# A change to a kernel

A Trainium2 kernel in Tile. Each change is traced through the code before it is run; then its result is given, and at the end why.

## The inputs

From the reference program:

~~~python
D_MODEL = 2048
BATCH = 1
SEQ = 256
DEPTH = 1
H_A = 8
KV_A = 2
HPG_A = H_A // KV_A
HD_A = 128
L_CMP = 32
STRIDE_CMP = 16
L_SEL = 64
N_SEL = 8
WIN_A = 512
H_B = 8
KV_B = 2
HPG_B = H_B // KV_B
HD_B = 64
WIN_B = 128
H_C = 4
HD_C = 128
BLK_C = 256
TOPK_C = 3
Q_BLOCK = 128
GATHER_CHUNK = 64
N_GROUPS = 4
EXP_PER_GROUP = 8
N_EXPERTS = N_GROUPS * EXP_PER_GROUP
D_EXPERT = 256
TOPK_EXPERT = 2
LN_EPS = 1e-5
NEG_INF = -1e30
Q_A_W = H_A * HD_A
KV_A_W = 3 * 2 * KV_A * HD_A
GATE_A_W = 3 * H_A
Q_B_W = H_B * HD_B
KV_B_W = KV_B * HD_B
C_W = H_C * HD_C
MERGE_W = 3 * D_MODEL
IN_WIDTHS = (Q_A_W, KV_A_W, GATE_A_W, Q_B_W, KV_B_W, KV_B_W, C_W, C_W, C_W, MERGE_W)
D_IN = sum(IN_WIDTHS)
kernel_name = 'hybrid_nsa_swa_moba_hmoe'
~~~

The reference program's inputs, by name, type and shape:

~~~text
x: float32 [1, 256, 2048]
w_in: float32 [1, 2048, 11032]
nsa_cmp_pos: float32 [1, 2, 32, 128]
nsa_cmp_w: float32 [1, 2, 32, 128, 128]
sink_b: float32 [1, 8]
w_br_a: float32 [1, 1024, 2048]
w_br_b: float32 [1, 512, 2048]
w_br_c: float32 [1, 512, 2048]
w_out: float32 [1, 2048, 2048]
ln1_g: float32 [1, 2048]
ln1_b: float32 [1, 2048]
w_group: float32 [1, 2048, 4]
b_group: float32 [1, 4]
w_router: float32 [1, 2048, 32]
b_router: float32 [1, 32]
w_gate: float32 [1, 32, 2048, 256]
w_up: float32 [1, 32, 2048, 256]
w_down: float32 [1, 32, 256, 2048]
ln2_g: float32 [1, 2048]
ln2_b: float32 [1, 2048]
~~~

## The kernel

This version passes the check below. Parts that the changes do not touch are left out, as marked.

~~~python
import math
from contextlib import ExitStack
import concourse.bass as bass
import concourse.tile as tile
from concourse import mybir
from concourse.masks import make_identity
from concourse._compat import with_exitstack
F32 = mybir.dt.float32
F32R = mybir.dt.float32r
I32 = mybir.dt.int32
AF = mybir.ActivationFunctionType
ALU = mybir.AluOpType
AX = mybir.AxisListType
PSUM = bass.MemoryType.PSUM
P = 128
T = 256
NB = 2
D = 2048
KD = D // P
# ... lines 20 to 22 left out
BIG = 1.0e30
EPS = 1e-5
ALPHA = 2.0 ** 0.25
NE = 32
DE = 256
CAP = 32
NQ = NE // 4
MAX_EXT = 15
IF_AT = 5
KC = 8
LAST = ((0, 512), (512, 512), (1024, 512), (1536, 256), (1792, 256))
V_SLC, V_WIN, V_B, V_C, V_G = 0, 256, 512, 640, 1152
@with_exitstack
def hybrid_layer(ctx, tc, ins, out, taps=None):
    nc = tc.nc
    ve, sc, pe, gp = nc.vector, nc.scalar, nc.tensor, nc.gpsimd
# ... lines 39 to 41 left out
    cst = ctx.enter_context(tc.tile_pool(name="cst", bufs=1, side="left"))
    ident = cst.tile([P, P], F32, name="ident")
    make_identity(nc, ident)
    def const(shape, nm, dt=F32):
        return cst.tile([P, *shape], dt, name=nm)
    def iota(alloc, nm, shape, pattern, base, mult):
        t = alloc(shape, nm)
        gp.iota(t, pattern=pattern, base=base, channel_multiplier=mult, allow_small_or_imprecise_dtypes=True)
# ... lines 50 to 62 left out
    psb = psb_stack.enter_context(tc.tile_pool(name="psb", bufs=1, space=PSUM, reuse_waits="tile"))
# ... lines 64 to 66 left out
    zp = z_stack.enter_context(tc.tile_pool(name="zp", bufs=1, side="right", reuse_waits="tile"))
    def psum_mm(name):
        return psa.tile([P, 512], F32, tag="mm", bufs=4, name=name)
    def split(hi, lo, src):
        sc.copy(out=hi, in_=src)
        ve.tensor_tensor(out=lo, in0=src, in1=hi.bitcast(F32), op=ALU.subtract)
    def load_chunk(src, shape, name):
        raw = w_pool.tile([P, *shape], F32, tag="raw", bufs=3, name=f"raw_{name}")
        nc.sync.dma_start(out=raw, in_=src)
# ... lines 76 to 79 left out
    def split_chunk(src, a, b, name, parts=1):
        raw = load_chunk(src, [a, b], name)
        wh, wl = halves(a, b, name)
        for i in range(0, a, a // parts):
            c = slice(i, i + a // parts)
# ... lines 85 to 98 left out
    for i, tag in ((2, "oh"), (3, "ol")):
        pair = o_pool.tile([P, 2, KD, P], F32R, tag=tag, name=f"z{i}hl")
        zfirst.append((pair[:, 0], pair[:, 1]))
    def load_x(k0, k1, cuts=1):
        raw = xg.tile([P, k1 - k0, T], F32, tag="gm", bufs=6, name=f"raw_x{k0}")
        n = (k1 - k0) // cuts
        for c in range(cuts):
            def part(c=c):
                s, d = slice(k0 + c * n, k0 + c * n + n), slice(c * n, c * n + n)
                nc.sync.dma_start(out=raw[:, d, :], in_=ins["xT"][:, s, :])
                split(xh[:, s, :], xl[:, s, :], raw[:, d, :])
            yield part
    def load_z(blocks, k0, k1):
        n = k1 - k0
        raw = w_pool.tile([P, len(blocks), n, P], F32, tag="raw", bufs=3, name=f"raw_z{blocks[0]}_{k0}")
        for j, i in enumerate(blocks):
            def part(j=j, i=i):
                nc.sync.dma_start(out=raw[:, j], in_=ins["wz"][i][:, k0:k1])
                for q in range(0, n, 4):
                    c = slice(k0 + q, k0 + q + 4)
# ... lines 119 to 134 left out
    nc.sync.dma_start(out=pos_sb, in_=ins["pos"])
    sink_bc = zp.tile([P, 8], F32, name="sink_bc")
    nc.sync.dma_start(out=sink_bc, in_=ins["sink"].partition_broadcast(P))
    dist = zp.tile([P, 2, P], F32, name="dist")
    gp.iota(dist, pattern=[[-P, 2], [-1, P]], base=P, channel_multiplier=1, allow_small_or_imprecise_dtypes=True)
    mask = zp.tile([P, 2, P], F32, name="mask")
    gp.memset(mask, 0.0)
    gp.affine_select(out=mask[:, 0, :], in_=mask[:, 0, :], pattern=[[1, P]], compare_op=ALU.is_gt,
                     fill=-BIG, base=0, channel_multiplier=-1)
    gp.affine_select(out=mask[:, 1, :], in_=mask[:, 1, :], pattern=[[-1, P]], compare_op=ALU.is_ge,
                     fill=-BIG, base=0, channel_multiplier=1)
# ... lines 146 to 148 left out
    gp.iota(distc, pattern=[[P, 2], [-16, 15]], base=-31, channel_multiplier=1, allow_small_or_imprecise_dtypes=True)
    ve.tensor_scalar(out=okc, in0=distc, scalar1=0.0, scalar2=None, op0=ALU.is_ge)
    ve.tensor_scalar(out=maskc, in0=okc, scalar1=1.0, scalar2=BIG, op0=ALU.subtract, op1=ALU.mult)
    sel_k = zp.tile([P, 30], F32, name="sel_k")
    sel_v = zp.tile([P, 2, 4, 32], F32, name="sel_v")
    gp.memset(sel_k, 0.0)
    gp.memset(sel_v, 0.0)
    for par in range(2):
        gp.affine_select(out=sel_k, in_=sel_k, pattern=[[-1, 30]], compare_op=ALU.not_equal, fill=1.0,
                         base=-32 * par, channel_multiplier=1)
        for g in range(2):
            gp.affine_select(out=sel_v[:, g], in_=sel_v[:, g], pattern=[[0, 4], [-1, 32]], compare_op=ALU.not_equal,
                             fill=1.0, base=-(64 + 32 * par + 15 * g), channel_multiplier=1)
# ... lines 162 to 164 left out
    def project(dst, scale=1.0):
# ... lines 166 to 169 left out
        else:
            wh, wl = split_chunk(ins["wz"][i], KD, P, f"z{i}", 4 if i < NF + 2 else 1)
# ... lines 172 to 175 left out
        sc.activation(out=part, in_=ps[:, T:2 * T], func=AF.Copy, scale=scale)
        ve.scalar_tensor_tensor(out=dst, in0=ps[:, :T], scalar=scale, in1=part, op0=ALU.mult, op1=ALU.add)
    def zt(nm, nblk, tag=None, bufs=1):
# ... lines 179 to 181 left out
    gp.memset(cin_all[:, :, :, 30:32], 0.0)
    for kv in range(2):
# ... lines 184 to 186 left out
        src = cin_all[:, kv]
        for g in range(2):
            win = t[:, g, :].rearrange("p (n l) -> p l n", l=16)
            for h in range(2):
                ve.tensor_tensor(
                    out=src[:, 16 * h:16 * h + 16, 15 * g:15 * g + 15], in0=win[:, :, h:h + 15],
                    in1=pos_sb[:, kv, 16 * h:16 * h + 16].unsqueeze(2).to_broadcast([P, 16, 15]), op=ALU.add)
        cin.append(src)
    psc = psb.tile([P, 512], F32, tag="o", bufs=1, name="pscmp")
    def cmp_chunk(c):
        raw = load_chunk(ins["cmpw"][c], [2, 8, P], f"cw{c}")
# ... lines 198 to 228 left out
    ve.tensor_copy(out=csum, in_=psc[:, 0:P])
# ... lines 230 to 235 left out
    ve.tensor_copy(out=kcmp.rearrange("p g n -> p (g n)"), in_=psk[:, 0:30])
    ve.tensor_copy(out=vcmp.rearrange("p g d -> p (g d)"), in_=psk[:, P:3 * P])
    vs = zp.tile([P, NB, NVT * NV], F32, tag="vs", name="vs")
    def project_tok(evac, src, ncol, name, ah=xh, al=xl, k0=0, nk=KD, cuts=1, parts=1):
        w = ncol // cuts
        pss = [[psum_mm(f"ps{name}_{tb}_{h}")[:, 0:w] for tb in range(NB)] for h in range(cuts)]
        for c in range(nk // 4):
            wh, wl = split_chunk(src[c], 4, ncol, f"{name}_{c}", parts)
            for h in range(cuts):
                cols = slice(h * w, h * w + w)
                for tb in range(NB):
                    t = slice(tb * P, tb * P + P)
                    for k4 in range(4):
                        k = k0 + 4 * c + k4
                        for j, (a, b) in enumerate(((ah, wh), (ah, wl), (al, wh))):
# ... lines 251 to 255 left out
    for n in range(NVT):
        project_tok(lambda tb, p_: sc.copy(out=vs[:, tb, n * NV:(n + 1) * NV], in_=p_), ins["wv"][n], NV, f"v{n}")
    ge = zp.tile([P, NB, 8, 3], F32, name="ge")
    glog = vs[:, :, V_G:V_G + 24].rearrange("p b (h c) -> p b h c", c=3)
    ve.tensor_scalar(out=ge, in0=glog, scalar1=-80.0, scalar2=None, op0=ALU.max)
    sc.activation(out=ge, in_=ge, func=AF.Exp, scale=-1.0)
    ve.tensor_scalar(out=ge, in0=ge, scalar1=1.0, scalar2=None, op0=ALU.add)
# ... lines 263 to 266 left out
    def after(first, ins_, why):
        tc.add_manual_dep(ins_.ins, first.ins.name,
                          mybir.DependencyInfo(mybir.DependencyClass.NoSync, mybir.DependencyReason.DATA), reason=why)
    def later(fn):
        pending.append(fn)
    def run_pending(tr):
        fns = pending[:]
        pending.clear()
        for fn in fns:
            first = fn()
            if tr is not None:
                after(tr, first, "output products go behind the next transposes")
# ... lines 279 to 284 left out
    def attn_probs(name, ps, bias, bias0, sink=None, gate=None):
        s = zp.tile([P, 3 * P], F32, tag="sprob", bufs=3, name=f"s_{name}")
        st = zp.tile([P, 8], F32, tag="sstat", bufs=4, name=f"st_{name}")
        init = -3.0e38 if sink is None else sink
        ve.tensor_tensor_reduce(out=s[:, 0:P], in0=ps[:, 0:P], in1=bias0, scale=1.0, scalar=init,
                                op0=ALU.add, op1=ALU.max, accum_out=st[:, 0:1])
        ve.tensor_tensor_reduce(out=s[:, P:3 * P], in0=ps[:, P:3 * P], in1=bias, scale=1.0, scalar=init,
                                op0=ALU.add, op1=ALU.max, accum_out=st[:, 1:2])
        ve.tensor_scalar(out=st[:, 2:4], in0=st[:, 0:2], scalar1=-1.0, scalar2=None, op0=ALU.mult)
        sc.activation(out=s[:, 0:P], in_=s[:, 0:P], func=AF.Exp, bias=st[:, 2:3], accum_out=st[:, 4:5])
        last_exp[0] = sc.activation(out=s[:, P:3 * P], in_=s[:, P:3 * P], func=AF.Exp, bias=st[:, 3:4],
                                    accum_out=st[:, 5:6])
        if sink is not None:
            last_exp[0] = sc.activation(out=st[:, 6:8], in_=st[:, 2:4], func=AF.Exp, bias=sink)
            ve.tensor_tensor(out=st[:, 4:6], in0=st[:, 4:6], in1=st[:, 6:8], op=ALU.add)
        if gate is not None:
            ve.tensor_tensor(out=st[:, 4:6], in0=st[:, 4:6], in1=gate, op=ALU.mult)
        ve.reciprocal(out=st[:, 4:6], in_=st[:, 4:6])
        ve.tensor_scalar(out=s[:, 0:P], in0=s[:, 0:P], scalar1=st[:, 4:5], scalar2=None, op0=ALU.mult)
        ve.tensor_scalar(out=s[:, P:3 * P], in0=s[:, P:3 * P], scalar1=st[:, 5:6], scalar2=None, op0=ALU.mult)
        pt = psb.tile([P, 512], F32, tag="t", bufs=1, name=f"pt_{name}")
        for j in range(3):
            tr = pe.transpose(pt[:, j * P:(j + 1) * P], s[:, j * P:(j + 1) * P], ident)
        pT = zp.tile([P, 3 * P], F32, tag="pT", bufs=3, name=f"pT_{name}")
        sc.copy(out=pT, in_=pt[:, 0:3 * P])
        run_pending(tr)
        return pT
    def attn_out(po, pT, v0, v1, start, stop):
        first = pe.matmul(po[:, 0:2 * P], v0, pT[:, 0:2 * P], start=start, stop=False)
        pe.matmul(po[:, P:2 * P], v1, pT[:, 2 * P:3 * P], start=False, stop=stop)
        return first
    def evac_o(po, p0, p1, chunk):
        sc.copy(out=oh_[p0:p1, chunk, :], in_=po[p0:p1, :T])
        ve.tensor_tensor(out=ol_[p0:p1, chunk, :], in0=po[p0:p1, :T],
                         in1=oh_[p0:p1, chunk, :].bitcast(F32), op=ALU.subtract)
    def cmp_probs(i, q):
        g = i // 4
        ps = psb.tile([P, 512], F32, tag="s", bufs=2, name=f"psc{i}")
        pv = ps[:, 0:30].rearrange("p (b n) -> p b n", b=2)
        for tb in range(NB):
# ... lines 325 to 327 left out
        ve.scalar_tensor_tensor(out=s, in0=distc, scalar=-(2.0 ** -(i + 1)), in1=pv, op0=ALU.mult, op1=ALU.add)
        ve.tensor_tensor(out=s, in0=s, in1=maskc, op=ALU.add)
        ve.tensor_reduce(out=mx, in_=s, axis=AX.X, op=ALU.max)
        ve.tensor_tensor(out=s, in0=s, in1=mx.unsqueeze(2).to_broadcast([P, 2, 15]), op=ALU.subtract)
        last_exp[0] = sc.activation(out=s, in_=s, func=AF.Exp)
        ve.tensor_reduce(out=mx, in_=s, axis=AX.X, op=ALU.add)
        ve.tensor_tensor(out=mx, in0=mx, in1=ge[:, :, i, 0], op=ALU.mult)
        ve.reciprocal(out=mx, in_=mx)
        ve.tensor_tensor(out=s, in0=s, in1=okc, op=ALU.mult)
        ve.tensor_tensor(out=s, in0=s, in1=mx.unsqueeze(2).to_broadcast([P, 2, 15]), op=ALU.mult)
        pt = psb.tile([P, 512], F32, tag="t", bufs=1, name=f"ptc{i}")
        for tb in range(NB):
            tr = pe.transpose(pt[0:15, tb * P:(tb + 1) * P], s[:, tb, :], ident)
        cT = zp.tile([P, T], F32, tag="cT", bufs=2, name=f"cT{i}")
        sc.copy(out=cT[0:15, :], in_=pt[0:15, 0:T])
        run_pending(tr)
        return cT
    for i in range(8):
# ... lines 346 to 357 left out
        bias = zp.tile([P, 2, P], F32, tag="bias", bufs=2, name=f"bias{i}")
        ve.scalar_tensor_tensor(out=bias[:, 1, :], in0=dist[:, 1, :], scalar=-slope, in1=mask[:, 1, :],
                                op0=ALU.mult, op1=ALU.add)
        ve.tensor_scalar(out=bias[:, 0, :], in0=dist[:, 0, :], scalar1=-slope, scalar2=None, op0=ALU.mult)
        bf = bias.rearrange("p a b -> p (a b)")
        b0 = bias[:, 1, :]
# ... lines 364 to 369 left out
        for br, (kt, vo) in enumerate(((kslc, V_SLC), (kwin, V_WIN))):
            nm = f"a{br}_{i}"
            pT = attn_probs(nm, *attn_scores((nm, qa[:, 0], kt[:, g])), bf, b0, gate=ge[:, :, i, br + 1])
            def branch_out(i=i, br=br, pT=pT, c0=vo + g * P, po=po):
                first = attn_out(po[0], pT, vs[:, 0, c0:c0 + P], vs[:, 1, c0:c0 + P], False, br == 1)
                if br == 1:
                    evac_o(po[0], 0, P, i)
                return first
            later(branch_out)
        if i < 4:
            both = []
            for h, gb_ in ((i, 0), (i + 4, 64)):
                both.append((f"b{h}", qbs[i][gb_:gb_ + 64], kb[gb_:gb_ + 64, 0]))
            pTs = []
            for h, ps in zip((i, i + 4), attn_scores(*both)):
                biasw = zp.tile([P, 2, P], F32, tag="biasw", bufs=2, name=f"biasw{h}")
                ve.scalar_tensor_tensor(out=biasw, in0=dist, scalar=-(2.0 ** -(h + 1)), in1=mask, op0=ALU.mult, op1=ALU.add)
                pTs.append(attn_probs(f"b{h}", ps, biasw.rearrange("p a b -> p (a b)"), b0 if h == i else biasw[:, 1, :],
                                      sink=sink_bc[:, h:h + 1]))
            def b_out(i=i, pTs=pTs):
                po = psb.tile([P, 512], F32, tag="o", bufs=1, name=f"pob{i}")
                first = None
                for c, n, blk, p in ((0, 2 * P, 0, 0), (P, P, 1, 2 * P)):
                    for j, pT in enumerate(pTs):
                        c0 = V_B + 64 * j
                        op = pe.matmul(po[64 * j:64 * j + 64, c:c + n], vs[:, blk, c0:c0 + 64], pT[:, p:p + n],
                                       start=(blk == 0), stop=(blk == 1))
                        first = first or op
                evac_o(po, 0, P, 8 + i)
                return first
            later(b_out)
        if i % 2 == 1:
            pT = attn_probs(f"c{i}", *attn_scores((f"c{i}", qm[:, 0], km[:, 0])), bf, b0)
            def c_out(i=i, c=i // 2, pT=pT):
                po = psb.tile([P, 512], F32, tag="o", bufs=1, name=f"poc{i}")
                c0 = V_C + c * P
                first = attn_out(po, pT, vs[:, 0, c0:c0 + P], vs[:, 1, c0:c0 + P], True, True)
                evac_o(po, 0, P, 12 + c)
                return first
# ... lines 409 to 415 left out
    gp.memset(ones, 1.0)
    ln1 = const([512], "ln1")
    gp.memset(ln1, 0.0)
    for j, nm in enumerate(("ln1_g", "ln1_b")):
        nc.sync.dma_start(out=ln1[4 * j:4 * j + 4, :], in_=ins[nm].rearrange("o (n f) -> (o n) f", n=4))
    nc.sync.dma_start(out=rbias, in_=ins["br"].partition_broadcast(P))
    nc.sync.dma_start(out=g1T, in_=ins["ln1_gT"])
    nc.sync.dma_start(out=b1T, in_=ins["ln1_bT"])
    psc_stack = ExitStack()
    psc = psc_stack.enter_context(tc.tile_pool(name="psc", bufs=1, space=PSUM, reuse_waits="tile"))
    mp = phase_a.enter_context(tc.tile_pool(name="mp", bufs=1, side="right", reuse_waits="tile"))
# ... lines 427 to 430 left out
    nc.sync.dma_start(out=wrg, in_=ins["wr"])
    gm = {}
    def gate_tile(n, b):
        i = 3 * n + b
        t = xg.tile([P, NB, 512], F32, tag="gm", bufs=6, name=f"gm{i}")
        project_tok(lambda tb, p_: sc.copy(out=t[:, tb, :], in_=p_), ins["wg"][i], 512, f"g{i}")
# ... lines 437 to 442 left out
    ve.tensor_tensor(out=rtmp, in0=wrg, in1=b1T.unsqueeze(2).to_broadcast([P, KD, 36]), op=ALU.mult)
    ve.tensor_reduce(out=rsum[:, 0, :], in_=rtmp.rearrange("p k c -> p c k"), axis=AX.X, op=ALU.add)
    ve.tensor_tensor(out=wrg, in0=wrg, in1=g1T.unsqueeze(2).to_broadcast([P, KD, 36]), op=ALU.mult)
    ve.tensor_reduce(out=rsum[:, 1, :], in_=wrg.rearrange("p k c -> p c k"), axis=AX.X, op=ALU.add)
    prs = psc.tile([P, 512], F32, tag="tr", bufs=2, name="prs")
    pe.matmul(prs[:, 0:72], ones, rsum.rearrange("p a c -> p (a c)"), start=True, stop=True)
    ve.tensor_tensor(out=rbias, in0=rbias, in1=prs[:, 0:36], op=ALU.add)
    ve.tensor_scalar(out=rsum[:, 1, :], in0=prs[:, 36:72], scalar1=1.0 / D, scalar2=None, op0=ALU.mult)
    ve.tensor_tensor(out=wrg, in0=wrg, in1=rsum[:, 1:2, :].to_broadcast([P, KD, 36]), op=ALU.subtract)
    for n in range(4):
        for b, (k0, nk) in enumerate(((0, 8), (8, 4), (12, 4))):
            g = gm[n, b]
            sg = sc.activation(out=g, in_=g, func=AF.Sigmoid)
            tc.add_manual_dep(sg.ins, last_exp[0].ins.name,
                              mybir.DependencyInfo(mybir.DependencyClass.NoSync, mybir.DependencyReason.DATA),
                              reason="one table switch")
            def merge(tb, p_):
                ve.tensor_tensor(out=g[:, tb], in0=g[:, tb], in1=p_, op=ALU.mult)
                if b:
                    ve.tensor_tensor(out=gm[n, 0][:, tb], in0=gm[n, 0][:, tb], in1=g[:, tb], op=ALU.add)
            project_tok(merge, ins["wbr"][n][k0 // 4:], 512, f"b{n}{b}", oh_, ol_, k0, nk)
        for tb in range(NB):
            pt = psc.tile([P, 4, P], F32, tag="tr", bufs=2, name=f"psm{n}{tb}")
            for d in range(4):
                pe.transpose(pt[:, d, :], gm[n, 0][:, tb, d * P:(d + 1) * P], ident)
            t = slice(tb * P, tb * P + P)
            split(mh[:, 4 * n:4 * n + 4, t], ml[:, 4 * n:4 * n + 4, t], pt)
# ... lines 470 to 474 left out
    r = e1.tile([P, NB, D], F32, name="res")
# ... lines 476 to 478 left out
    gp.memset(eps, EPS)
    pl = [psc.tile([P, 36], F32, tag=f"lg{tb}", bufs=1, name=f"pl{tb}") for tb in range(NB)]
    for n in range(4):
        xt = mp.tile([P, NB, 512], F32, tag="xt", bufs=2, name=f"xt{n}")
        nc.sync.dma_start(out=xt, in_=ins["x"][:, :, n * 512:(n + 1) * 512].rearrange("b p f -> p b f"))
        cuts = 2 if n == 3 else 1
        w = 512 // cuts
        def residual(tb, p_, h=0):
            cs = slice(n * 512 + h * w, n * 512 + h * w + w)
            ve.scalar_tensor_tensor(out=r[:, tb, cs], in0=xt[:, tb, h * w:h * w + w], scalar=ALPHA, in1=p_, op0=ALU.mult, op1=ALU.add)
            ve.bn_stats(out=st1[:, tb, n + h, :], in_=r[:, tb, cs])
        project_tok(residual, ins["wo"][n], 512, f"o{n}", mh, ml, cuts=cuts)
        if n == 2:
            sc.activation(out=warm, in_=st1[:, 0, 2, 1:2], func=AF.Sqrt, scale=0.0, bias=eps)
        rT = mp.tile([P, NB, 4, P], F32, tag="rT", bufs=1, name=f"rT{n}")
        for h in range(cuts):
            dd = range(h * 4 // cuts, (h + 1) * 4 // cuts)
            for tb in range(NB):
                pt = psc.tile([P, 4, P], F32, tag="tr", bufs=2, name=f"psr{n}{tb}{h}")
                for d in dd:
                    pe.transpose(pt[:, d, :], r[:, tb, n * 512 + d * P:n * 512 + (d + 1) * P], ident)
                (ve.tensor_copy if tb and n == 3 else sc.copy)(out=rT[:, tb, dd[0]:dd[-1] + 1], in_=pt[:, dd[0]:dd[-1] + 1])
            for tb in range(NB):
                for d in dd:
                    k = 4 * n + d
                    pe.matmul(pl[tb], rT[:, tb, d, :], wrg[:, k, :], start=(k == 0), stop=(k == KD - 1))
    phase_a.close()
    psc_stack.close()
    psa_stack.close()
    def sb_pool(nm, side):
        return ctx.enter_context(tc.tile_pool(name=nm, bufs=1, side=side, reuse_waits="tile"))
    rgl = sb_pool("rgl", "left")
    xep = sb_pool("xep", "left")
    rga = sb_pool("rga", "right")
    rgw = [sb_pool(f"rgw{i}", "right") for i in range(3)]
    xp = sb_pool("xp", "right")
    rp = sb_pool("rp", "right")
    rgm = sb_pool("rgm", "right")
    psm = ctx.enter_context(tc.tile_pool(name="psm", bufs=1, space=PSUM, reuse_waits="tile"))
    slots = [(p_, n_) for p_, n_ in ((ring0, 1), (rgl, 2), (rga, 2), *((q_, 1) for q_ in rgw), (rgm, 2)) for _ in range(n_)]
    ring_no = [0]
    def ring(nm):
        pool, bufs = slots[ring_no[0] % len(slots)]
        ring_no[0] += 1
        return pool.tile([P, 4096], F32, tag="ring", bufs=bufs, name=nm)
    def gather_x(nm):
        return xep.tile([P, KD, P], F32, tag="xe", bufs=1, name=nm)
    def load_gu(qd):
        ws = []
        for c in range(KC):
            w = ring(f"wgu{qd}_{c}")
            nc.sync.dma_start(out=w, in_=ins["wgu"][qd, c].rearrange("p e k f -> p (e k f)"))
            ws.append(w.rearrange("p (e k f) -> p e k f", e=4, k=2))
        return ws
    def load_d(qd, c):
        w = ring(f"wd{qd}_{c}")
        nc.sync.dma_start(out=w, in_=ins["wd"][qd, c].rearrange("p e f d -> p (e f d)"))
        return w.rearrange("p (e f d) -> p e f d", e=4, f=2)
    def load_last(h):
        w = ring(f"wdl{h}")[:, 0:2048]
        nc.sync.dma_start(out=w, in_=ins["wdl"][h].rearrange("p e f d -> p (e f d)"))
        return w.rearrange("p (e f d) -> p e f d", e=4, f=2)
    ws0 = load_gu(0)
    def norm_row(t, src):
        nc.sync.dma_start(out=t[0:1, :], in_=src)
        gp.partition_broadcast(t, t[0:1, :])
        return t
    def small(shape, nm, dt=F32):
        return rp.tile([P, *shape], dt, name=nm)
    def norm_stats(st, nm):
        mv = const([NB, 2], f"mv{nm}")
        rs = const([NB, 2], f"rs{nm}")
        for tb in range(NB):
            ve.bn_aggr(out=mv[:, tb, :], in_=st[:, tb, :, :])
        sc.activation(out=rs[:, :, 0], in_=mv[:, :, 1], func=AF.Sqrt, bias=eps)
        ve.reciprocal(out=rs[:, :, 0], in_=rs[:, :, 0])
        return mv, rs
    pad(rp, 320, "pad_e")
    mv1, rs1 = norm_stats(st1, "1")
    ve.scalar_tensor_tensor(out=rs1[:, :, 1], in0=mv1[:, :, 0], scalar=-1.0, in1=rs1[:, :, 0], op0=ALU.mult, op1=ALU.mult)
    rev = iota(small, "rev", [8], [[-1, 8]], 8, 0)
    lg = small([NB, 36], "lg")
    for tb in range(NB):
        ve.scalar_tensor_tensor(out=lg[:, tb, :], in0=pl[tb], scalar=rs1[:, tb, 0:1], in1=rbias, op0=ALU.mult, op1=ALU.add)
    gl_, el = lg[:, :, 0:4], lg[:, :, 4:36].rearrange("p b (g e) -> p b g e", g=4)
    def rev_bc(n, shape):
        t = rev[:, 8 - n:8]
        for _ in range(len(shape) - 2):
            t = t.unsqueeze(1)
        return t.to_broadcast(shape)
    class FirstMax:
        def __init__(self, src, nm):
            self.src, self.shape = src, list(src.shape)
            self.m = small(self.shape[1:-1] + [1], f"m_{nm}")
            self.k = small(self.shape[1:], f"k_{nm}")
            self.km = small(self.shape[1:-1] + [1], f"km_{nm}")
        def steps(self):
            n = self.shape[-1]
            return [
                lambda: ve.tensor_reduce(out=self.m, in_=self.src, axis=AX.X, op=ALU.max),
                lambda: ve.tensor_tensor(out=self.k, in0=self.src, in1=self.m.to_broadcast(self.shape), op=ALU.is_equal),
                lambda: ve.tensor_tensor(out=self.k, in0=self.k, in1=rev_bc(n, self.shape), op=ALU.mult),
                lambda: ve.tensor_reduce(out=self.km, in_=self.k, axis=AX.X, op=ALU.max),
                lambda: ve.tensor_tensor(out=self.k, in0=self.k, in1=self.km.to_broadcast(self.shape), op=ALU.is_equal),
            ]
    el2 = small([NB, 4, 8], "el2")
    f1, f2, fg = FirstMax(el, "e1"), FirstMax(el2, "e2"), FirstMax(gl_, "g")
    for a_, b_ in zip(f1.steps(), fg.steps()):
        a_()
        b_()
    ve.scalar_tensor_tensor(out=el2, in0=f1.k, scalar=-2.0 * BIG, in1=el, op0=ALU.mult, op1=ALU.add)
    for a_ in f2.steps():
        a_()
    gb = fg.k.unsqueeze(3).to_broadcast([P, NB, 4, 8])
    asg = small([NB, 4, 8], "asg")
    ve.tensor_tensor(out=asg, in0=f1.k, in1=f2.k, op=ALU.add)
    ve.tensor_tensor(out=asg, in0=asg, in1=gb, op=ALU.mult)
    rows = {}
    filler = [None]
    def row_pair(n, behind=None):
        for j in range(2):
            ps = rows[n, j] = psm.tile([P, 512], F32, tag=("sc", "dn")[j], bufs=2, name=f"ln1_{n}{j}")
            for h in (0, 256):
                filler[0] = op = pe.matmul(ps[:, h:h + 256], ident[:, 4 * j + n:4 * j + n + 1].to_broadcast([P, P]), ln1[:, h:h + 256],
                          start=True, stop=True)
                if behind is not None:
                    after(behind, op, "rows wait for the first experts")
    row_pair(0)
    row_pair(1)
    tri = rp.tile([P, 2, P], F32, tag="hT", bufs=1, name="tri")[:, 0, :]
    gp.affine_select(out=tri, in_=ones, pattern=[[1, P]], compare_op=ALU.is_gt, fill=0.0, base=0, channel_multiplier=-1)
    iot = iota(small, "iot", [P], [[1, P]], 1, 0)
    af = asg.rearrange("p b g e -> p b (g e)")
    pp = psm.tile([P, 3, NE], F32, tag="sm", bufs=1, name="pp")
    pp_op = pe.matmul(pp[:, 0, :], tri, af[:, 0, :], start=True, stop=True)
    after(filler[0], pp_op, "rows fill the wait for the routing")
    pe.matmul(pp[:, 1, :], ones, af[:, 0, :], start=True, stop=False)
    pe.matmul(pp[:, 1, :], tri, af[:, 1, :], start=False, stop=True)
    posm = small([NB, NE], "posm")
    ve.scalar_tensor_tensor(out=posm, in0=pp[:, 0:2, :], scalar=1.0, in1=af, op0=ALU.add, op1=ALU.mult)
    def slots_of(G, cw, nm):
        ps = psm.tile([P, 512], F32, tag="sm", bufs=1, name=f"psl{nm}")
        n = cw.shape[-1]
        for tb in range(NB):
# ... lines 623 to 645 stand in the diff
    def back_onehot(ps, parts, token_col, nm):
        wsl = rp.tile([P, 2], F32, tag="wsl", bufs=2, name=f"wsl{nm}")
        GT = xp.tile([P, T], F32, tag="GT", bufs=1, name=f"GT{nm}")
        for (p0, p1, col) in parts:
            ve.tensor_copy(out=wsl[p0:p1, 0:1], in_=ps[p0:p1, col:col + 1])
        ve.tensor_copy(out=wsl[:, 1:2], in_=ps[:, token_col:token_col + 1])
        for tb in range(NB):
            ve.tensor_scalar(out=GT[:, tb * P:(tb + 1) * P], in0=iot, scalar1=float(tb * P), scalar2=wsl[:, 1:2],
                             op0=ALU.add, op1=ALU.is_equal)
        return wsl, GT
    def gather(G, xe, c, nm):
        ps = psm.tile([P, 512], F32, tag="xt", bufs=2, name=f"psx{nm}{c}")[:, 0:2 * P].rearrange("p (a b) -> p a b", a=2)
        for kk in range(2):
            k = 2 * c + kk
            for tb in range(NB):
                pe.matmul(ps[:, kk, :], x1[:, tb, k * P:(k + 1) * P], G[:, tb, :], start=(tb == 0), stop=(tb == 1))
        for kk in range(2):
            k = 2 * c + kk
            if c % 2 == 0:
                sc.activation(out=xe[:, k, :], in_=ps[:, kk, :], func=AF.Identity, scale=g1T[:, k:k + 1], bias=b1T[:, k:k + 1])
            else:
                ve.tensor_scalar(out=xe[:, k, :], in0=ps[:, kk, :], scalar1=g1T[:, k:k + 1], scalar2=b1T[:, k:k + 1],
                                 op0=ALU.mult, op1=ALU.add)
    def onehots(qd):
        G = xp.tile([P, NB, P], F32, tag="G", bufs=1, name=f"G{qd}")
        op = ve.tensor_tensor(
            out=G.rearrange("p b (e s) -> p b e s", e=4),
            in0=iot[:, 0:CAP].unsqueeze(1).unsqueeze(1).to_broadcast([P, NB, 4, CAP]),
# ... lines 674 to 696 stand in the diff
        for f in range(2):
            for e in range(4):
                op = pe.matmul(ps[e * CAP:(e + 1) * CAP, :], hT[:, f, e * CAP:(e + 1) * CAP], wdn[:, e, f, :],
                               start=(f == 0), stop=(f == 1), tile_position=(0, e * CAP))
        return ps, op
    G0, g0_op = onehots(0)
    x1 = xp.tile([P, NB, D], F32, name="x1")
    for n in range(4):
        c = slice(n * 512, n * 512 + 512)
        for tb in range(NB):
            sc.activation(out=x1[:, tb, c], in_=r[:, tb, c], func=AF.Identity, scale=rs1[:, tb, 0:1], bias=rs1[:, tb, 1:2])
    def residual(n):
        c = slice(n * 512, n * 512 + 512)
        for tb in range(NB):
            first = ve.scalar_tensor_tensor(out=r[:, tb, c], in0=x1[:, tb, c], scalar=ALPHA, in1=rows[n, 0], op0=ALU.mult, op1=ALU.mult)
            tc.add_manual_dep(first.ins, g0_op.ins.name,
                              mybir.DependencyInfo(mybir.DependencyClass.NoSync, mybir.DependencyReason.DATA),
                              reason="routing goes first")
            ve.scalar_tensor_tensor(out=r[:, tb, c], in0=rows[n, 1], scalar=ALPHA, in1=r[:, tb, c], op0=ALU.mult, op1=ALU.add)
    pg0 = quad_gu(G0, ws0, "q0")
    gex = small([NB, 4], "gex")
    gw = small([NB, 1], "gw")
    ve.tensor_tensor(out=gex, in0=gl_, in1=fg.m.to_broadcast([P, NB, 4]), op=ALU.subtract)
    sc.activation(out=gex, in_=gex, func=AF.Exp)
    ve.tensor_reduce(out=gw, in_=gex, axis=AX.X, op=ALU.add)
    w2 = small([NB, 4, 1], "w2")
    w1 = small([NB, 4, 1], "w1")
    ve.tensor_tensor(out=w2, in0=f2.m, in1=f1.m, op=ALU.subtract)
    sc.activation(out=w2, in_=w2, func=AF.Exp)
    ve.tensor_scalar(out=w1, in0=w2, scalar1=1.0, scalar2=None, op0=ALU.add)
    ve.tensor_tensor(out=w1, in0=w1, in1=gw.unsqueeze(2).to_broadcast([P, NB, 4, 1]), op=ALU.mult)
    ve.reciprocal(out=w1, in_=w1)
    ve.tensor_tensor(out=w2, in0=w2, in1=w1, op=ALU.mult)
    for f_, w_ in ((f1, w1), (f2, w2)):
        ve.tensor_tensor(out=f_.k, in0=f_.k, in1=w_.to_broadcast([P, NB, 4, 8]), op=ALU.mult)
    ve.tensor_tensor(out=f1.k, in0=f1.k, in1=f2.k, op=ALU.add)
    comb = small([NB, NE + 1], "comb")
    ve.tensor_tensor(out=comb[:, :, 0:NE].rearrange("p b (g e) -> p b g e", g=4), in0=f1.k, in1=gb, op=ALU.mult)
    gp.iota(comb[:, :, NE:NE + 1], pattern=[[P, NB], [0, 1]], base=1, channel_multiplier=1,
            allow_small_or_imprecise_dtypes=True)
    pc = psm.tile([P, NE], F32, tag="sm", bufs=1, name="pc")
# ... lines 738 to 743 left out
    ve.tensor_copy(out=cnt, in_=pc)
    ve.tensor_scalar(out=ext, in0=cnt, scalar1=float(CAP), scalar2=None, op0=ALU.is_gt)
    ve.scalar_tensor_tensor(out=ext, in0=cnt, scalar=float(CAP + P), in1=ext, op0=ALU.is_gt, op1=ALU.add)
    ve.tensor_reduce(out=n_ext, in_=ext, axis=AX.X, op=ALU.add)
    ve.tensor_copy(out=n_ext_i, in_=n_ext)
    residual(0)
    residual(1)
    for n in (2, 3):
        row_pair(n, gu_op[0])
        residual(n)
    def crowded():
        total = nc.values_load(n_ext_i[0:1, 0:1], min_val=0, max_val=MAX_EXT)
        with tc.If(total > 0):
# ... lines 757 to 760 left out
            for sft in (1, 2, 4, 8, 16):
                ve.tensor_copy(out=cum[:, 1 - cur, 0:sft], in_=cum[:, cur, 0:sft])
                ve.tensor_tensor(out=cum[:, 1 - cur, sft:], in0=cum[:, cur, sft:], in1=cum[:, cur, 0:NE - sft], op=ALU.add)
# ... lines 764 to 767 left out
            quad_of = iota(small, "quad_of", [NQ, 4], [[1, NQ], [0, 4]], 0, 0).rearrange("p q e -> p (q e)")
            ve.memset(jt, 0.0)
            with tc.For_i(0, total, 1):
# ... lines 771 to 776 left out
                def pick(dst, src):
                    ve.tensor_tensor(out=tmp, in0=ohe, in1=src, op=ALU.mult)
                    ve.tensor_reduce(out=dst, in_=tmp, axis=AX.X, op=ALU.add)
# ... lines 780 to 782 left out
                pick(v[:, 4:5], quad_of)
                ve.scalar_tensor_tensor(out=v[:, 5:6], in0=v[:, 4:5], scalar=-4.0, in1=v[:, 0:1], op0=ALU.mult, op1=ALU.add)
                ve.tensor_copy(out=ei, in_=v[:, 4:6])
                ve.tensor_tensor(out=v[:, 1:2], in0=jt, in1=v[:, 1:2], op=ALU.subtract)
                ve.tensor_scalar(out=v[:, 1:2], in0=v[:, 1:2], scalar1=float(P), scalar2=float(CAP), op0=ALU.mult, op1=ALU.add)
                cj = rp.tile([P, NB, 2], F32, tag="ocj", bufs=1, name="ocj")
                ve.tensor_copy(out=cj[:, :, 1:2], in_=comb[:, :, NE:NE + 1])
                G = xp.tile([P, NB, P], F32, tag="G", bufs=1, name="Gx")
                for tb in range(NB):
                    pick(v[:, 2:3], posm[:, tb, :])
                    ve.tensor_tensor(out=v[:, 2:3], in0=v[:, 2:3], in1=v[:, 1:2], op=ALU.subtract)
                    ve.tensor_scalar(out=G[:, tb, :], in0=iot, scalar1=v[:, 2:3], scalar2=None, op0=ALU.is_equal)
                    pick(cj[:, tb, 0:1], comb[:, tb, 0:NE])
                rq = nc.sync.value_load(ei[0:1, 0:1], min_val=0, max_val=NQ - 1)
                re = nc.sync.value_load(ei[0:1, 1:2], min_val=0, max_val=3)
                ws = []
                for h in range(2):
                    w = ring(f"wguo{h}").rearrange("p (c x) -> p c x", c=4)
                    nc.sync.dma_start(out=w, in_=ins["wgu"][bass.ds(rq, 1), 4 * h:4 * h + 4, :, bass.ds(re, 1)]
                                      .rearrange("q c p e k f -> p (q c) (e k f)"))
                    ws.append(w)
                wd = ring("wdo").rearrange("p (c x) -> p c x", c=4)
                nc.sync.dma_start(out=wd, in_=ins["wd"][bass.ds(rq, 1), :, :, bass.ds(re, 1)]
                                  .rearrange("q c p e f d -> p (q c) (e f d)"))
                xo = gather_x("xo")
                for c in range(KC):
                    gather(G, xo, c, "ox")
                wsl, GT = back_onehot(slots_of(G, cj, "ox"), ((0, P, 0),), 1, "ox")
                pg = psm.tile([P, 512], F32, tag="gu", bufs=1, name="pgo")
                for k in range(KD):
                    pe.matmul(pg, xo[:, k, :], ws[k // 8][:, k % 8 // 2, k % 2 * 512:(k % 2 + 1) * 512],
                              start=(k == 0), stop=(k == KD - 1))
                hT = glu(pg, wsl, "ox")
                for c0 in range(0, D, 512):
                    ps = psm.tile([P, 512], F32, tag="dn", bufs=2, name=f"psdo{c0}")
                    for f in range(2):
# ... lines 819 to 891 stand in the diff
    f = lambda a: np.ascontiguousarray(a)
    x = np.asarray(inputs["x"])[0]
    w_in = np.asarray(inputs["w_in"])[0]
    A = {}
    A["x"] = f(x.reshape(NB, P, D))
    A["xT"] = f(x.T.reshape(KD, P, T).transpose(1, 0, 2))
    qa, kva, ga = 0, 1024, 2560
    qb, kb, vb, qc, kc, vc, gmo = 2584, 3096, 3224, 3352, 3864, 4376, 4888
    kv = lambda br, w, g: kva + ((br * 2 + w) * 2 + g) * 128
    starts = [kv(0, 0, 0), kv(0, 0, 1), kv(0, 1, 0), kv(0, 1, 1), kv(1, 0, 0), kv(1, 0, 1), kv(2, 0, 0), kv(2, 0, 1)]
    blocks = [np.arange(s, s + 128) for s in starts + [kb]]
    for i in range(8):
        blocks.append(np.arange(qa + 128 * i, qa + 128 * i + 128))
        if i < 4:
            blocks.append(np.concatenate([np.arange(qb + 64 * h, qb + 64 * h + 64) for h in (i, 4 + i)]))
        if i % 2 == 1:
            blocks.append(np.arange(kc + 64 * (i - 1), kc + 64 * (i - 1) + 128))
            blocks.append(np.arange(qc + 64 * (i - 1), qc + 64 * (i - 1) + 128))
    cols = np.concatenate(blocks)
    A["wz"] = f(w_in[:, cols].reshape(KD, P, NZ, P).transpose(2, 1, 0, 3))
    vcols = np.concatenate([np.arange(kv(1, 1, 0), kv(1, 1, 0) + 256), np.arange(kv(2, 1, 0), kv(2, 1, 0) + 256),
                            np.arange(vb, vb + 128), np.arange(vc, vc + 512), np.arange(ga, ga + 24)])
    A["wv"] = f(w_in[:, vcols].reshape(4, 4, P, NVT, NV).transpose(3, 0, 2, 1, 4))
    A["wg"] = f(w_in[:, gmo:].reshape(4, 4, P, 3, 4, 512).transpose(4, 3, 0, 2, 1, 5).reshape(12, 4, P, 4, 512))
    A["cmpw"] = f(np.asarray(inputs["nsa_cmp_w"])[0].reshape(2, 4, 8, P, P).transpose(1, 3, 0, 2, 4))
    A["pos"] = f(np.asarray(inputs["nsa_cmp_pos"])[0].transpose(2, 0, 1))
    A["sink"] = f(np.asarray(inputs["sink_b"])[0])
    rows_b = np.concatenate([np.arange(64 * h, 64 * h + 64) for i in range(4) for h in (i, 4 + i)])
    wbr = np.concatenate([np.asarray(inputs["w_br_a"])[0], np.asarray(inputs["w_br_b"])[0][rows_b],
                          np.asarray(inputs["w_br_c"])[0]], 0)
    tile4 = lambda w: f(w.reshape(4, 4, P, 4, 512).transpose(3, 0, 2, 1, 4))
    A["wbr"] = tile4(wbr)
    A["wo"] = tile4(np.asarray(inputs["w_out"])[0])
    for n in ("ln1_g", "ln1_b", "ln2_g", "ln2_b"):
        A[n] = f(np.asarray(inputs[n]).reshape(1, D))
    for n in ("ln1_g", "ln1_b"):
# ... lines 928 to 933 left out
    A["wgu"] = f(np.concatenate([wg, wu], -1).reshape(NQ, 4, KC, 2, P, 2 * DE).transpose(0, 2, 4, 1, 3, 5))
    A["wd"] = f(np.asarray(inputs["w_down"])[0].reshape(NQ, 4, 2, P, 4, 512).transpose(0, 4, 3, 1, 2, 5))
    A["wdl"] = f(A["wd"][NQ - 1, 3].reshape(P, 4, 2, 2, 256).transpose(3, 0, 1, 2, 4))
    return A
def kernel(**inputs):
# ... lines 939 to 942 left out
    ins = {n: nc.dram_tensor(n, a.shape, mybir.dt.from_np(a.dtype), kind="ExternalInput").ap() for n, a in arrays.items()}
    out = nc.dram_tensor("out", (NB, P, D), F32, kind="ExternalOutput").ap()
    with tile.TileContext(nc) as tc:
        hybrid_layer(tc, ins, out)
    r = run_bass_kernel_spmd(nc, [arrays], core_ids=[0])
    return r.results[0]["out"].reshape(1, T, D)
~~~

## The check

Each version is built for the chip and then run in the instruction-level simulator with its race detector on. The run must end, and the outputs must be finite and agree with the reference within bounds. A version can fail by a data race, a semaphore race, a deadlock, NaN or inf, wrong values, a read of memory that it has not written, or a refusal by the build. The simulator fills memory that was never written with NaN and refuses most reads of bytes that still belong to an earlier tile. Tile gives a tile its slot at its first write; tiles of one tag take their slots in the order in which the code first writes them, while other ready work may be reordered; a deadlock over slots is found when the kernel is built.

## Change 1, to the kernel above

~~~diff
--- before.py
+++ after.py
@@ -623,23 +623,26 @@
             pe.matmul(ps[:, 0:n], G[:, tb, :], cw[:, tb, :], start=(tb == 0), stop=(tb == NB - 1))
         return ps
     scattered = [None]
-    def combine_back(y, GT, c0, nm, done=None, behind=None):
+    def combine_back(y, GT, c0, nm, done=None, banks=(("sc", 2), ("sc", 2))):
         c = slice(c0, c0 + y.shape[-1])
         for tb in range(NB):
-            ps = psm.tile([P, 512], F32, tag="sc", bufs=2, name=f"psy{nm}{tb}{c0}")[:, 0:y.shape[-1]]
-            op = scattered[0] = pe.matmul(ps, GT[:, tb * P:(tb + 1) * P], y, start=True, stop=True)
-            if behind is not None and tb == 0:
-                after(behind, op, "the last columns go first")
+            ps = psm.tile([P, 512], F32, tag=banks[tb][0], bufs=banks[tb][1], name=f"psy{nm}{tb}{c0}")[:, 0:y.shape[-1]]
+            op = pe.matmul(ps, GT[:, tb * P:(tb + 1) * P], y, start=True, stop=True)
+            if scattered[0] is not None:
+                after(scattered[0], op, "outputs in the order of their columns")
+                scattered[0] = op
             ve.tensor_tensor(out=r[:, tb, c], in0=r[:, tb, c], in1=ps, op=ALU.add)
             if done:
                 done(tb)
-    def glu(pg, wsl, nm):
+    def glu(pg, wsl, nm, between=None):
         hs = rp.tile([P, DE], F32, tag="hs", bufs=1, name=f"hs{nm}")
         sc.activation(out=hs, in_=pg[:, 0:DE], func=AF.Silu)
         ve.scalar_tensor_tensor(out=hs, in0=hs, scalar=wsl[:, 0:1], in1=pg[:, DE:2 * DE], op0=ALU.mult, op1=ALU.mult)
         pt = psm.tile([P, 512], F32, tag="sm", bufs=1, name=f"pth{nm}")
         for f in range(2):
-            pe.transpose(pt[:, f * P:(f + 1) * P], hs[:, f * P:(f + 1) * P], ident)
+            op = pe.transpose(pt[:, f * P:(f + 1) * P], hs[:, f * P:(f + 1) * P], ident)
+            if between and f == 0:
+                after(between(gu_op[0]), op, "offsets fill the wait for the last gates")
         hT = rp.tile([P, 2, P], F32, tag="hT", bufs=1, name=f"hT{nm}")
         ve.tensor_copy(out=hT, in_=pt[:, 0:2 * P].rearrange("p (f s) -> p f s", f=2))
         return hT
@@ -674,23 +677,27 @@
             in1=posm[:, :, 4 * qd:4 * qd + 4].unsqueeze(3).to_broadcast([P, NB, 4, CAP]), op=ALU.is_equal)
         return G, op
     gu_op = [None]
-    def quad_gu(G, ws, nm):
+    def quad_gu(G, ws, nm, before_last=None):
         xe = gather_x(f"xe{nm}")
         pg = psm.tile([P, 512], F32, tag="gu", bufs=1, name=f"pg{nm}")
         gather(G, xe, 0, nm)
         for c in range(KC):
             if c + 1 < KC:
                 gather(G, xe, c + 1, nm)
+            elif before_last:
+                last = before_last(gu_op[0])
             for kk in range(2):
                 k = 2 * c + kk
                 for e in range(4):
                     gu_op[0] = pe.matmul(pg[e * CAP:(e + 1) * CAP, :], xe[:, k, e * CAP:(e + 1) * CAP],
                                          ws[c][:, e, kk, :], start=(k == 0), stop=(k == KD - 1), tile_position=(0, e * CAP))
+                    if before_last and c == KC - 1 and kk == 0 and e == 0:
+                        after(last, gu_op[0], "offsets fill the wait for the last weights")
         return pg
-    def down_out(ps, GT, c0, nm, done=None, behind=None):
+    def down_out(ps, GT, c0, nm, *tail):
         y = rp.tile([P, 512], F32, tag="y", bufs=2, name=f"y{nm}{c0}")[:, 0:ps.shape[-1]]
         sc.copy(out=y, in_=ps)
-        combine_back(y, GT, c0, nm, done, behind)
+        combine_back(y, GT, c0, nm, *tail)
     def quad_down(wdn, hT, c0, nm):
         n = wdn.shape[-1]
         ps = psm.tile([P, 512], F32, tag="dn", bufs=2, name=f"psd{nm}{c0}")[:, 0:n]
@@ -819,73 +826,108 @@
                         pe.matmul(ps, hT[:, f, :], wd[:, c0 // 512, f * 512:(f + 1) * 512], start=(f == 0), stop=(f == 1))
                     down_out(ps, GT, c0, "ox")
                 ve.tensor_scalar(out=jt, in0=jt, scalar1=1.0, scalar2=None, op0=ALU.add)
+    ln2, acc = {}, {}
+    def load_ln2():
+        rows2 = ring("ln2")
+        for i, nm_ in enumerate(("ln2_g", "ln2_b")):
+            ln2[i] = norm_row(rows2[:, i * D:(i + 1) * D], ins[nm_])
+    def offset(n, tb, tag, bufs=2):
+        def fill(behind):
+            ps = acc[n, tb] = psm.tile([P, 512], F32, tag=tag, bufs=bufs, name=f"psn{n}{tb}")
+            op = pe.matmul(ps, ident, ln2[1][:, n * 512:(n + 1) * 512], start=True, stop=False)
+            after(behind, op, "offsets fill a wait")
+            return op
+        return fill
+    def offsets(*fills):
+        def fill(behind):
+            for f_ in fills:
+                behind = f_(behind)
+            return behind
+        return fill
     for qd in range(NQ):
         nm = f"q{qd}"
+        end = qd == NQ - 1
         if qd == IF_AT:
             crowded()
+        if end:
+            load_ln2()
         G = onehots(qd)[0] if qd else G0
-        pg = quad_gu(G, load_gu(qd), nm) if qd else pg0
+        pg = quad_gu(G, load_gu(qd), nm, offsets(offset(0, 0, "xt"), offset(0, 1, "xt")) if end else None) if qd else pg0
         wsl, GT = back_onehot(slots_of(G, comb, nm), [(e * CAP, (e + 1) * CAP, 4 * qd + e) for e in range(4)], NE, nm)
-        hT = glu(pg, wsl, nm)
-        if qd == NQ - 1:
+        hT = glu(pg, wsl, nm, offset(1, 0, "sc") if end else None)
+        if end:
             break
         for c in range(4):
             ps, _ = quad_down(load_d(qd, c), hT, 512 * c, nm)
             down_out(ps, GT, 512 * c, nm)
     sc.activation(out=warm, in_=hT[:, 0, 0:1], func=AF.Sqrt, scale=0.0, bias=eps)
+    ln2_g, ln2_b = ln2[0], ln2[1]
     st2 = small([NB, len(LAST), 6], "st2")
-    ln2 = {}
-    downs = []
-    for n, (c0, nc_) in enumerate(LAST):
-        def stats(tb, n=n, c0=c0, nc_=nc_):
-            ve.bn_stats(out=st2[:, tb, n, :], in_=r[:, tb, c0:c0 + nc_])
-        wd = load_d(NQ - 1, n) if n < 3 else load_last(n - 3)
-        if n == 0:
-            rows2 = ring("ln2")
-            for i, nm_ in enumerate(("ln2_g", "ln2_b")):
-                ln2[i] = norm_row(rows2[:, i * D:(i + 1) * D], ins[nm_])
-        downs.append((*quad_down(wd, hT, c0, nm), c0, stats))
-        if n == len(LAST) - 2:
-            continue
-        behind = None
-        for ps, op, c, st in downs:
-            behind = downs[-1][1] if len(downs) > 1 and c != c0 else None
-            down_out(ps, GT, c, nm, st, behind)
-        downs = []
-    ln2_g, ln2_b = ln2[0], ln2[1]
-    acc = {}
-    for (n, tb), tag, bufs in (((0, 0), "xt", 2), ((0, 1), "xt", 2), ((1, 0), "gu", 1), ((1, 1), "sm", 1)):
-        ps = acc[n, tb] = psm.tile([P, 512], F32, tag=tag, bufs=bufs, name=f"psn{n}{tb}")
-        after(scattered[0], pe.matmul(ps, ident, ln2_b[:, n * 512:(n + 1) * 512], start=True, stop=False), "offsets fill a wait")
+    def gain(tb, n):
+        c = slice(n * 512, n * 512 + 512)
+        ve.tensor_tensor(out=r[:, tb, c], in0=r[:, tb, c], in1=ln2_g[:, c], op=ALU.mult)
+    def last_down(n):
+        c0, nc_ = LAST[n]
+        ps, op = quad_down(load_d(NQ - 1, n) if n < 3 else load_last(n - 3), hT, c0, nm)
+        if scattered[0] is not None:
+            after(scattered[0], op, "outputs in the order of their columns")
+        scattered[0] = op
+        return ps
+    def last_out(n, ps):
+        c0, nc_ = LAST[n]
+        down_out(ps, GT, c0, nm, lambda tb: ve.bn_stats(out=st2[:, tb, n, :], in_=r[:, tb, c0:c0 + nc_]),
+                 (("gu", 1), ("sm", 1)))
+    d0 = last_down(0)
+    scattered[0] = offset(1, 1, "sc")(scattered[0])
+    last_out(0, d0)
+    d1 = last_down(1)
+    last_out(1, d1)
+    for n in range(2):
+        for tb in range(NB):
+            gain(tb, n)
+    d2 = last_down(2)
+    d3 = last_down(3)
+    last_out(2, d2)
+    d4 = last_down(4)
+    last_out(3, d3)
+    last_out(4, d4)
+    offsets(offset(2, 0, "dn"), offset(2, 1, "dn"))(scattered[0])
     mv2, rs2 = norm_stats(st2, "2")
     ve.scalar_tensor_tensor(out=rs2[:, :, 1], in0=mv2[:, :, 0], scalar=-1.0, in1=rs2[:, :, 0], op0=ALU.mult, op1=ALU.mult)
-    dg = xp.tile([P, NB, P], F32, tag="G", bufs=1, name="dg")
-    for tb in range(NB):
-        ve.tensor_scalar(out=dg[:, tb, :], in0=ident, scalar1=rs2[:, tb, 0:1], scalar2=None, op0=ALU.mult)
+    dgs = xp.tile([P, NB, P], F32, tag="GT", bufs=1, name="dgs")
+    dgr = xp.tile([P, NB, P], F32, tag="G", bufs=1, name="dgr")
+    for dg, i in ((dgs, 1), (dgr, 0)):
+        for tb in range(NB):
+            sc.activation(out=dg[:, tb, :], in_=ident, func=AF.Copy, scale=rs2[:, tb, i:i + 1])
     def centred(tb, c):
         v = r[:, tb, c]
         ve.scalar_tensor_tensor(out=v, in0=v, scalar=mv2[:, tb, 0:1], in1=ln2_g[:, c], op0=ALU.subtract, op1=ALU.mult)
         return v
+    def by_sum(n, tb):
+        c = slice(n * 512, n * 512 + 512)
+        v = r[:, tb, c]
+        pe.matmul(acc[n, tb], dgs[:, tb, :], ln2_g[:, c], start=False, stop=True)
+        ve.scalar_tensor_tensor(out=v, in0=v, scalar=rs2[:, tb, 0:1], in1=acc[n, tb], op0=ALU.mult, op1=ALU.add)
+        nc.sync.dma_start(out=out[tb, :, c], in_=v)
+    def by_copy(n, tb):
+        c = slice(n * 512, n * 512 + 512)
+        v = centred(tb, c)
+        pe.matmul(acc[n, tb], dgr[:, tb, :], v, start=False, stop=True)
+        sc.copy(out=v, in_=acc[n, tb])
+        sc.dma_start(out=out[tb, :, c], in_=v)
     def finish(tb, c0, w):
         c = slice(c0, c0 + w)
         v = centred(tb, c)
         ve.scalar_tensor_tensor(out=v, in0=v, scalar=rs2[:, tb, 0:1], in1=ln2_b[:, c], op0=ALU.mult, op1=ALU.add)
         nc.sync.dma_start(out=out[tb, :, c], in_=v)
-    finish(0, 1024, 512)
-    for n, tb in acc:
-        c = slice(n * 512, n * 512 + 512)
-        v = centred(tb, c)
-        pe.matmul(acc[n, tb], dg[:, tb, :], v, start=False, stop=True)
-        sc.copy(out=v, in_=acc[n, tb])
-        sc.dma_start(out=out[tb, :, c], in_=v)
-    for tb, c0, w in ((0, 1536, 512), (1, 1536, 256)):
-        c = slice(c0, c0 + w)
-        v = r[:, tb, c]
-        sc.activation(out=v, in_=v, func=AF.Identity, scale=rs2[:, tb, 0:1], bias=rs2[:, tb, 1:2])
-        gp.tensor_tensor(out=v, in0=v, in1=ln2_g[:, c], op=ALU.mult)
-        gp.tensor_tensor(out=v, in0=v, in1=ln2_b[:, c], op=ALU.add)
-        nc.sync.dma_start(out=out[tb, :, c], in_=v)
-    finish(1, 1024, 512)
+    by_copy(2, 0)
+    by_sum(0, 0)
+    by_copy(2, 1)
+    by_sum(0, 1)
+    by_sum(1, 0)
+    by_sum(1, 1)
+    finish(0, 1536, 512)
+    finish(1, 1536, 256)
     finish(1, 1792, 256)
 def pack(inputs):
     import numpy as np
~~~

### Trace

1. Hunks in the diff's order.
 - `combine_back`: loses `behind`, gains `banks`; PSUM tags "sc", or "gu"/"sm" for the last quad. `scattered[0]` becomes a chain of manual dependencies.
 - `glu`: gains `between`, which adds one matmul around its transposes (tag "sm" for `pt`).
 - `quad_gu`: gains `before_last`, called at c = 7.
 - `down_out`: passes `*tail` through.
 - New helpers `load_ln2`, `offset`, `offsets`. `load_ln2` takes one tile from `ring` and now runs before `load_gu(7)`.
 - Quad loop: the last quad places offsets in "xt" (two banks) and "sc" (one).
 - Tail: `gain`, `last_down`, `last_out`, offsets in "sc" and "dn"; `dgs` under tag "GT", `dgr` under tag "G"; new finishers `by_sum` and `by_copy`.

2. PSUM, first trips. The tags are sc 2, dn 2, sm 1, xt 2, gu 1, which is 8 banks. Each tile is at most [P, 512] fp32, one bank, so the total is unchanged.
 In quad 7, `gather(G, xe, c + 1, nm)` makes its last "xt" tile at c = 6. At c = 7 `before_last` writes psn00 and psn01 in "xt". Does a later "xt" tile wait on these? No gather follows quad 7, so holding both to the end blocks nothing.

3. Tag "sc": psn10 is written inside `glu` of quad 7 and psn11 after d0. From there `last_out` passes `(("gu", 1), ("sm", 1))`, so no later tile asks for "sc". The earlier users, the psy tiles of quad 6, are released by their vector adds. This closes.

4. Tags "gu" and "sm": `pgq7` is last read by the `scalar_tensor_tensor` in `glu`, and `pthq7` by the copy into hT. `psl` is read by `back_onehot` before that. The first `last_out` can take both banks once those reads end. psy for later n rotates after each add.

5. Tag "dn": d0 and d1 are copied out one at a time. d2 and d3 are both live, then `last_out(2, d2)` precedes d4's first write in readiness. The chain makes psy of n = 2 follow d3, and d4's last matmul follow that psy. The copy of d2 needs no PE work written after d2's, so there is no cycle. This closes.

6. Manual edges in `glu`: the first transpose waits for the psn10 matmul, and that waits behind `gu_op[0]`, the last gate matmul. The edges run forward. The matmul reads `ln2[1]`, so the ln2 load must have landed; step 8 looks at where it sits.

7. Values of the tail. Columns 0 to 1023: `gain` forms r·g, `by_sum` adds diag(-mean·rs) times g onto b and then rs·(r·g). That is (r - mean)·rs·g + b. `gain` is written after the `bn_stats` of columns 0 to 511 and 512 to 1023 in `last_out(0)` and `last_out(1)`, so the statistics see r unscaled. Columns 1024 to 1535 use `by_copy` for both blocks; 1536 to 2047 use `finish`. Every column is covered once per block.
 Accumulation: each offset matmul has start=True over a full 512-column bank on 128 partitions, and the second has start=False. The Trainium skill's PSUM page says a first matmul clears only the bank it writes, and no two open offset groups share a bank here. VectorE takes one PSUM input in `by_sum`, and the "GT" tile is 256 elements either way. These close.

8. The ring. `slots` is ring0 (1), rgl (2), rga (2), rgw0, rgw1, rgw2 (1 each), rgm (2). That is 10 entries: index 0 ring0, 1–2 rgl, 3–4 rga, 5 rgw0, 6 rgw1, 7 rgw2, 8–9 rgm. The pick is `slots[ring_no[0] % len(slots)]`. Which pool does "ln2" get?
 - `ws0 = load_gu(0)`: numbers 0 to 7. Quad 0 `load_d`: 8 to 11.
 - Quads 1 to 4 take 12 each: 12 to 59.
 - `crowded()` at `IF_AT = 5` traces its body once: wguo0, wguo1, wdo are 60, 61, 62.
 - Quad 5: 63 to 74. Quad 6: 75 to 86.
 - `load_ln2()` at quad 7: number 87. 87 % 10 = 7, so pool rgw2, bufs = 1.

9. Who follows in rgw2? `load_gu(7)` takes 88 to 95. `last_down(0)` loads number 96, index 6, rgw1. `last_down(1)` calls `load_d(NQ - 1, 1)`: number 97, index 7, rgw2 again. With one buffer, that tile's first write, its DMA, needs the release of "ln2".
 The left-out lines of `crowded` and lines 738 to 743 could hold another `ring` call, though no name read in the printed lines needs one. The counts rest on the printed calls.

10. When is "ln2" released? A release follows all accessors. Those include `gain`, the second matmul of `by_sum`, `centred` and `finish`, all in the tail. `finish(1, 1792, 256)` reads `ln2_g` and `ln2_b` and uses `rs2` and `mv2`. These come from `norm_stats(st2, "2")`, which aggregates `st2` for all five n. The n = 1 entry is written by `last_out(1, d1)`, and d1 is the matmul on ring tile 97.
 So 97 waits for ln2's last reader, that reader for rs2, rs2 for st2 of n = 1, and that for 97. This is a cycle that no reordering breaks.

11. Did the old place have it? There ring("ln2") came after `load_d(NQ - 1, 0)`: load_gu(7) at 87 to 94, load_d at 95, ln2 at 96, then 97 to 100. Number 106 never came, so nothing followed it in its pool. Moving the load nine tiles earlier brings the wrap inside the kernel.

12. Does ln2's own load stall earlier? Number 77, a quad 6 gate weight, held rgw2 before it and is released by quad 6's matmuls. ln2 loads normally, and the offsets of quad 7 can run.

13. Weighing. PSUM banks, accumulation groups and the arithmetic of the tail close. The single-buffer pool rgw2 is asked for a second tile while its first must live to the last output. It follows on every schedule and is met when slots are assigned at build time, before any value is simulated. The forecast is a deadlock over the ring slot; the remaining doubt is the unseen ring calls, which would shift the index.

Verdict before the run: it deadlocks (chance of passing: 5 in 100).

### Result

The version deadlocked.

~~~text
DeadlockException: Deadlock detected!
Tile wd7_1_7909 (needed by I-7910, InstDMACopy from kernel.py::535) is waiting for a slot of tag 'ring' of pool 'rgw2' (bufs=1); all of that tag's slots are held by ln2_7713.
If the tiles on a line above must be live at the same time, raise bufs= for their tag or give some of them another tag.
  line 987, in kernel: with tile.TileContext(nc) as tc:
~~~

## Trying a fix

Steps 8 to 10 found it: ln2_7713 is ring number 87, wd7_1_7909 is 97, both in single-slot rgw2, and I-7910 is the latter's load. A repair needs fewer than ten calls after ln2; taking it after `load_gu(7)` makes it 95.

~~~diff
--- before.py
+++ after.py
@@ -850,8 +850,9 @@
         if qd == IF_AT:
             crowded()
+        G = onehots(qd)[0] if qd else G0
+        ws = load_gu(qd) if qd else ws0
         if end:
             load_ln2()
-        G = onehots(qd)[0] if qd else G0
-        pg = quad_gu(G, load_gu(qd), nm, offsets(offset(0, 0, "xt"), offset(0, 1, "xt")) if end else None) if qd else pg0
+        pg = quad_gu(G, ws, nm, offsets(offset(0, 0, "xt"), offset(0, 1, "xt")) if end else None) if qd else pg0
         wsl, GT = back_onehot(slots_of(G, comb, nm), [(e * CAP, (e + 1) * CAP, 4 * qd + e) for e in range(4)], NE, nm)
         hT = glu(pg, wsl, nm, offset(1, 0, "sc") if end else None)
~~~

`load_gu(7)` takes 87 to 94, ln2 95 in rgw0, and the last downs 96 to 100, so number 105 never comes. The slot's earlier holder, 85, is wd6_2, whose readers belong to quad 6 and need nothing of quad 7. The load still precedes the first offset, and no tile is added. The remaining risk is a fault in the new tail that the deadlock hid, such as the backward-written edge in `glu`. Chance of passing: 86 in 100.

The patched version passed the check.

The run confirms that the patch cures the deadlock; the patched version was not run on a chip. Fewer than ten later calls is one repair, not the only one: the message also names a larger `bufs=` or another tag. The backward-written edge in `glu`, named as the remaining risk, passed the check with the rest of the tail. The patch gives up the place ahead of `load_gu(7)`: ln2's load is now written behind those eight loads and waits for the release of wd6_2. Every offset and finisher of the change stays.

## Why change 1 failed

The rule is Tile's slot rule, which the check states and the message applies: a tile needs a free slot of its tag in its pool at its first write. `ring` reuses an entry of `slots` every ten calls, so a tile in a single-slot pool meets another request at the tenth call after it, and the build deadlocks if the tile's last reader needs what that request loads, as here. Before the change four followed ln2, and that short tail alone protected it.

On a chip. The build stops while the instructions are being ordered, so no program exists and nothing reaches a chip.

The trace in hindsight. Steps 8 to 10 decided it, and they hold: the ring count, the second request to rgw2, and the cycle through `st2` and `rs2`. Step 9 left open whether unprinted lines hold another `ring` call; the message agrees with the printed count. Step 6 is wrong that the edges run forward: in `glu` the first transpose is written before `between` writes the psn10 matmul that it waits for. That edge closes no cycle, as the patched run shows. The trace named no second fault, and the patched version passes with the PSUM placements and tail arithmetic of steps 2 to 7 unchanged.

To carry over. When a long-lived tile is loaded earlier from a rotating set of pools, number every later request and check whether its last reader needs a request that finds every buffer of its pool held.
